# A change to a kernel

A Trainium2 kernel in Tile. Each change is traced through the code before it is run; then its result is given, and at the end why.

## The inputs

From the reference program:

~~~python
D_MODEL = 1024
BATCH = 1
SEQ = 512
DEPTH = 2
RET_HEAD_DIM = 128
RET_WIDTH = D_MODEL // 2
RET_HEADS = RET_WIDTH // RET_HEAD_DIM
HGRN_HEAD_DIM = 128
HGRN_WIDTH = D_MODEL - RET_WIDTH
HGRN_HEADS = HGRN_WIDTH // HGRN_HEAD_DIM
MIX_WIDTH = RET_WIDTH + HGRN_WIDTH
IN_WIDTHS = [RET_WIDTH] * 4 + [HGRN_WIDTH] * 5
IN_COLS = sum(IN_WIDTHS)
RET_CHUNK = 128
HGRN_CHUNK = 64
ROPE_BASE = 10000.0
N_EXPERTS = 16
CAPACITY_FACTOR = 2
EXPERT_FF = 1024
NORM_EPS = 1e-6
kernel_name = "hymba_style_retention_hgrn2_expert_choice_encoder"
_drawn_inputs = setup_inputs
def setup_inputs(seed: int = 0) -> dict:
    key = jax.random.key(seed)
    ks = jax.random.split(key, 14)
    f32 = jnp.float32
    x = jax.random.normal(ks[0], (BATCH, SEQ, D_MODEL), f32)
    norm1_g = 1.0 + 0.02 * jax.random.normal(ks[1], (DEPTH, D_MODEL), f32)
    w_in = jax.random.normal(ks[2], (DEPTH, D_MODEL, IN_COLS), f32) * D_MODEL ** -0.5
    ret_norm_g = 1.0 + 0.02 * jax.random.normal(ks[3], (DEPTH, RET_WIDTH), f32)
    hgrn_norm_g = 1.0 + 0.02 * jax.random.normal(ks[4], (DEPTH, HGRN_WIDTH), f32)
    w_out = jax.random.normal(ks[5], (DEPTH, MIX_WIDTH, D_MODEL), f32) * MIX_WIDTH ** -0.5
    lower_bounds = 0.1 * jax.random.normal(ks[6], (DEPTH, HGRN_WIDTH), f32)
    norm2_g = 1.0 + 0.02 * jax.random.normal(ks[7], (DEPTH, D_MODEL), f32)
    w_router = jax.random.normal(ks[8], (DEPTH, D_MODEL, N_EXPERTS), f32) * D_MODEL ** -0.5
    w_gate = jax.random.normal(ks[9], (DEPTH, N_EXPERTS, D_MODEL, EXPERT_FF), f32) * D_MODEL ** -0.5
    w_up = jax.random.normal(ks[10], (DEPTH, N_EXPERTS, D_MODEL, EXPERT_FF), f32) * D_MODEL ** -0.5
    w_down = jax.random.normal(ks[11], (DEPTH, N_EXPERTS, EXPERT_FF, D_MODEL), f32) * EXPERT_FF ** -0.5
    final_norm_g = 1.0 + 0.02 * jax.random.normal(ks[12], (D_MODEL,), f32)
    return {"x": x, "norm1_g": norm1_g, "w_in": w_in, "ret_norm_g": ret_norm_g,
            "hgrn_norm_g": hgrn_norm_g, "w_out": w_out, "lower_bounds": lower_bounds,
            "norm2_g": norm2_g, "w_router": w_router, "w_gate": w_gate, "w_up": w_up,
            "w_down": w_down, "final_norm_g": final_norm_g}
def setup_inputs(seed=0):
    import zlib
    import numpy as np
    out = dict(_drawn_inputs(seed))
    spreads = {}
    factors = {'ret_norm_g': 8.966,
     'hgrn_norm_g': 8.664,
     'lower_bounds': 7.022,
     'final_norm_g': 8.324,
     'norm2_g': 4.857}
    for name, (base, spread) in spreads.items():
        noise = np.random.default_rng([zlib.crc32(name.encode()), seed]).standard_normal(out[name].shape)
        drawn = base * np.exp(spread * noise) if base else spread * noise
        out[name] = __import__('jax').numpy.asarray(drawn.astype(out[name].dtype))
    for name, factor in factors.items():
        out[name] = (out[name] * factor).astype(out[name].dtype)
    return out
~~~

## The kernel

This version passes the check below. Parts that the changes do not touch are left out, as marked.

~~~python
from collections import deque
from contextlib import ExitStack
import numpy as np
import concourse.bass as bass
import concourse.tile as tile
from concourse import mybir
F32 = mybir.dt.float32
F32R = mybir.dt.float32r
BF = mybir.dt.bfloat16
U8 = mybir.dt.uint8
AF = mybir.ActivationFunctionType
OP = mybir.AluOpType
P = 128
S = 512
D = 1024
NT = S // P
ND = D // P
NH = 4
DEPTH = 2
NE = 16
CAP = 64
EPS = 1e-6
LEVELS = (2, 4, 8, 16, 32, 64)
N_SLOTS = 22
PIECES = ((0, 512), (512, 256), (768, 256))
# ... lines 26 to 56 left out
class Kernel:
    def __init__(self, ctx, tc, a, out, depth=DEPTH, dump=None):
        self.tc, self.nc, self.a, self.out = tc, tc.nc, a, out
        self.depth, self.dump = depth, dump or {}
        pool = lambda name, bufs, **k: ctx.enter_context(tc.tile_pool(name=name, bufs=bufs, **k))
# ... lines 62 to 64 left out
        self.t4 = pool("t4", 6)
# ... lines 66 to 74 left out
    def slot(self, shape, dt=F32):
        if not self.free:
            raise MemoryError(f"no slot: {[t.name for _, t in self.owner.values()]} {list(self.loaded)}")
        i = self.free.popleft()
        self.n += 1
        t = self.sp.tile([P] + list(shape), dt, tag=f"s{i}", name=f"s{i}_{self.n}")
        self.owner[id(t)] = (i, t)
        return t
    def put(self, *tiles):
        for t in tiles:
            i, _ = self.owner.pop(id(t))
            self.free.append(i)
    def tmp2(self, dt=F32, shape=(512,)):
        self.n += 1
        return self.t2.tile([P] + list(shape), dt, tag="t2", name=f"t2_{self.n}")
    def tmp4(self, shape=(1024,), dt=F32):
        self.n += 1
        return self.t4.tile([P] + list(shape), dt, tag="t4", name=f"t4_{self.n}")
    def small(self, shape, dt=F32, tag=None, bufs=None):
        self.n += 1
        tag = tag or "sm" + "x".join(map(str, shape))
        return self.sm.tile([P] + list(shape), dt, tag=tag, name=f"sm_{self.n}", bufs=bufs)
    def pj(self):
        self.n += 1
        return self.ps.tile([P, 512], F32, tag="pj", name=f"pj_{self.n}", bufs=4)
    def pb(self):
        self.n += 1
        return self.ps.tile([P, 512], F32, tag="pb", name=f"pb_{self.n}", bufs=4)
# ... lines 103 to 139 left out
    def pump(self, until=None, ahead=99, kinds=None):
        while self.wq:
            if until is None:
                if not self.free or self.early() >= self.EARLY or kinds and self.wq[0][0][0] not in kinds or \
                        sum(1 for k in self.loaded if not kinds or k[0] in kinds) >= ahead:
                    return
            key = self.wq[0][0]
            self.load(*self.wq.popleft())
            if key == until:
                return
    def load(self, key, src, shape):
        t = self.slot(shape)
        for i, part in enumerate(src if isinstance(src, list) else [src]):
            dst = t[:, i] if isinstance(src, list) else t
            self.nc.sync.dma_start(dst if len(part.shape) > 2 or isinstance(src, list) else dst.rearrange("p k c -> p (k c)"), part)
        self.loaded[key] = t
    def early(self):
        return sum(1 for k in self.loaded if k[1] > self.layer)
    def take(self, key):
        if key not in self.loaded:
            self.pump(until=key)
        return self.loaded.pop(key)
    def consts(self):
        nc, a, cp = self.nc, self.a, self.cp
        self.rows = self.tmp2(shape=(P,))[:16]
        nc.sync.dma_start(self.rows, a["norm1_g"].rearrange("l (h p) -> (l h) p", p=P))
        self.ident = cp.tile([P, P], F32, name="ident")
        nc.sync.dma_start(self.ident, a["ident"])
        self.eps = cp.tile([P, 1], F32, name="eps")
        nc.vector.memset(self.eps, EPS)
        self.root()
        self.pick = cp.tile([P, 2, NH + 32], F32, name="pick")
        nc.vector.memset(self.pick, 0.0)
        for i, x in enumerate((1.0, 0.25)):
            nc.vector.memset(self.pick[:, i, NH:NH + 1], x)
    def norm_gain(self):
        nc = self.nc
        pt = self.pb()
        nc.tensor.transpose(pt[:, :16], self.rows, self.ident[:16, :16])
        self.cols1 = self.cp.tile([P, 16], F32, name="cols1")
        nc.vector.tensor_copy(self.cols1, pt[:, :16])
    def const_rows(self):
        self.rows = self.tmp2(shape=(P,))[:24]
        for i, nm in enumerate(("ret_norm_g", "hgrn_norm_g", "lower_bounds")):
            self.nc.sync.dma_start(self.rows[8 * i:8 * i + 8], self.a[nm].rearrange("l (h p) -> (l h) p", p=P))
        self.rows2 = self.tmp2(shape=(2 * P,))[:8]
        self.nc.sync.dma_start(self.rows2, self.a["norm2_g"].rearrange("l (j p) -> (l j) p", p=2 * P))
    def more_consts(self):
        nc, a, cp = self.nc, self.a, self.cp
        q = nc.gpsimd
        pt = self.pb()
        nc.tensor.transpose(pt[:, :24], self.rows, self.ident[:24, :24])
        for i in range(2):
            nc.tensor.transpose(pt[:, 24 + 8 * i:32 + 8 * i], self.rows2[:, self.apart(0, i)], self.ident[:8, :8])
        self.cols = cp.tile([P, 40], F32, name="cols")
        nc.vector.tensor_copy(self.cols[:, :24], pt[:, :24])
        nc.vector.tensor_copy(self.cols[:, 24:].rearrange("p (j two) -> p two j", two=2),
                              pt[:, 24:40].rearrange("p (two j) -> p two j", two=2))
        self.lmask = cp.tile([P, len(LEVELS), P], U8, name="lmask")
        lm = self.tmp4([len(LEVELS), P])
        q.dma_start(lm, a["lmask"])
        nc.gpsimd.tensor_copy(self.lmask, lm)
        for nm, shape in (("slots", [CAP]), ("sel", [NH + 1 + NT]), ("two", [P]), ("fold", [NE]), ("dec_k", [NH, 2])):
            t = cp.tile([P] + shape, F32, name=nm)
            setattr(self, nm, t)
            q.dma_start(t, a[nm])
        turns = self.tmp2(shape=(P + 2,))
        nc.gpsimd.memset(turns, 0.0)
        nc.gpsimd.memset(self.view(turns, 1, [[2, P // 2 + 1]]), 1.0)
        self.parity = cp.tile([P, P + 2], F32R, name="parity")
        nc.gpsimd.tensor_copy(self.parity, turns)
        self.selR = cp.tile([P, NH + 1], F32R, name="selR")
        nc.gpsimd.tensor_copy(self.selR, self.sel[:, :NH + 1])
        u = self.tmp2(shape=(P,))
        q.dma_start(u, a["upto"])
        self.upto, self.all = cp.tile([P, P], BF, name="upto"), cp.tile([P, P], BF, name="all")
        nc.gpsimd.tensor_copy(self.upto, u)
        nc.gpsimd.memset(self.all, 1.0)
        self.lower_bound()
    def lower_bound(self):
        nc, cp = self.nc, self.cp
        lb = cp.tile([P, 8, 4], F32, name="lbwork")
        l0, l1 = self.cols[:, 16:20], self.cols[:, 20:24]
        v = nc.vector
        v.tensor_tensor(lb[:, 0], l0, l1, op=OP.max)
        v.tensor_tensor(lb[:, 1], l0, lb[:, 0], op=OP.subtract)
        v.tensor_tensor(lb[:, 2], l1, lb[:, 0], op=OP.subtract)
        nc.scalar.activation(lb[:, 1:3], lb[:, 1:3], AF.Exp)
        v.tensor_tensor(lb[:, 3], lb[:, 1], lb[:, 2], op=OP.add)
# ... lines 229 to 231 left out
        v.tensor_tensor(lb[:, 5], lb[:, 1], lb[:, 2], op=OP.add)
        v.tensor_tensor(lb[:, 6], lb[:, 5], lb[:, 1], op=OP.subtract)
        v.tensor_scalar(lb[:, 7], lb[:, 6], -1.0, 1.0, op0=OP.mult, op1=OP.add)
        self.lb, self.omlb = lb[:, 6], lb[:, 7]
    @staticmethod
    def apart(lo, k):
        at = lo + k // 2 * 2 * P + k % 2
        return slice(at, at + 2 * P - 1, 2)
    def view(self, t, off, dims):
        return bass.AP(tensor=t.tensor, offset=t.offset + off, ap=[list(t.ap[0])] + [list(d) for d in dims])
    def squares(self, tt, part, lo, n, engine):
        nc = self.nc
        hv, s = self.h[tt // 2][:, tt % 2, lo:lo + n], self.ss[:, part, tt:tt + 1]
        junk = self.tmp2(BF)[:, :n]
        if engine is nc.scalar:
            nc.scalar.activation(junk, hv, AF.Square, accum_out=s)
        else:
            nc.vector.scalar_tensor_tensor(junk, hv, 1.0, hv, op0=OP.mult, op1=OP.mult, accum_out=s)
    def new_squares(self):
        self.ss = self.small([3, NT], tag="ss", bufs=2)
    def root(self):
        self.nc.scalar.activation(self.small([1], tag="root", bufs=1), self.eps, AF.Sqrt)
    def idle(self, n):
        pt, x = self.pb(), self.picked[0][0].rearrange("p t c -> p (t c)")
        for _ in range(n):
            self.nc.tensor.matmul(pt, lhsT=x[:, :P], rhs=x[:, :512], start=True, stop=True)
    def rstd(self, a, b):
        r = self.small([NT], tag="r")[:, a:b]
        for _ in self.rstd_steps(a, b, r):
            pass
        return r
    def rstd_steps(self, a, b, out):
        nc, v = self.nc, self.nc.vector
        w = self.small([3, NT], tag="rstd")[:, :, a:b]
        v.scalar_tensor_tensor(w[:, 0], self.ss[:, 0, a:b], D * EPS, self.ss[:, 1, a:b], op0=OP.add, op1=OP.add)
        nc.scalar.activation(w[:, 1], w[:, 0], AF.Sqrt, scale=1.0 / D)
        yield
        v.reciprocal(w[:, 1], w[:, 1])
        v.tensor_tensor(w[:, 2], w[:, 1], w[:, 1], op=OP.mult)
        v.scalar_tensor_tensor(w[:, 2], w[:, 2], -0.5 / D, w[:, 0], op0=OP.mult, op1=OP.mult)
        v.scalar_tensor_tensor(out, w[:, 2], 1.5, w[:, 1], op0=OP.add, op1=OP.mult)
    def load_h(self, src):
        self.h = [self.slot([2, D]) for _ in range(2)]
        for tt in range(NT):
            self.nc.sync.dma_start(self.h[tt // 2][:, tt % 2], src[:, tt])
    def begin(self, l):
        self.mix_layer, self.nsplit, self.parts, self.wo = l, 0, {}, {}
        self.turned = {}
    def turn_in(self, ks, banks):
        for tt in range(NT):
            for k, pt in zip(ks, banks):
                self.nc.tensor.transpose(pt[:, tt * P:(tt + 1) * P], self.h[tt // 2][:, tt % 2, k * P:(k + 1) * P],
                                         self.ident)
        self.turned.update(zip(ks, banks))
    def gain1(self, k):
        return self.cols1[:, 8 * self.mix_layer + k:8 * self.mix_layer + k + 1]
    def evacuate_turned(self, k, x, engine):
        if engine is self.nc.scalar:
            engine.activation(x, self.turned[k], AF.Copy, scale=self.gain1(k))
        else:
            engine.tensor_scalar(x, self.turned[k], self.gain1(k), None, op0=OP.mult)
        self.turned[k] = (x,)
    def norm1(self, l):
        nc, v = self.nc, self.nc.vector
        if l == 0:
            self.begin(0)
            self.new_squares()
            self.norm_gain()
            banks = [self.pj() for _ in range(4)] + [self.pb() for _ in range(4)]
            self.turn_in(range(ND), banks)
            for tt in range(NT):
                self.squares(tt, 0, 0, 512, nc.scalar)
                self.squares(tt, 1, 512, 512, v)
        r = self.rstd(0, NT)
        if l > 0:
            self.evacuate_turned(6, self.xg[:, 2], v)
            for t in self.h:
                nc.gpsimd.dma_start(self.hd[:, 2 * self.h.index(t):2 * self.h.index(t) + 2], t)
        self.put(*self.h)
        if l > 0:
            self.split(0)
        self.evacuate_turned(0, self.tmp2(), nc.scalar)
        if l == 0:
            self.split(0)
        pr = self.pj()
        for tt in range(NT):
            nc.tensor.matmul(pr[:, tt * P:(tt + 1) * P], lhsT=r[:, tt:tt + 1].to_broadcast([P, P]), rhs=self.ident,
                             start=True, stop=True)
        rb = self.tmp2()
# ... lines 321 to 323 left out
        for k in range(ND):
            H, L = self.xH[k // 4][:, k % 4], self.xL[k // 4][:, k % 4]
            t = self.turned.pop(k)
            if k % 2 == 0:
                pair = self.tmp4([2, S])
            x = pair[:, k % 2]
            if isinstance(t, tuple):
# ... lines 331 to 334 left out
            if k == 0:
                nc.scalar.activation(rb, pr, AF.Copy)
                v.tensor_tensor(L, x, H, op=OP.subtract)
                if l > 0:
                    self.evacuate_turned(7, self.xg[:, 3], v)
                continue
            if late:
                v.tensor_tensor(*late, op=OP.subtract)
                late = None
            if k % 2:
                nc.gpsimd.tensor_tensor(L, x, H, op=OP.subtract)
            else:
                late = L, x, H
# ... lines 348 to 351 left out
    WAITS, RATE = (1, 1, 2), 0.7
    EARLY = 5
    COSTS = (1.2, 1.3, 0.65, 1.9)
    BUDGET = (1.0, 1.2, 1.0, 0.9, 2.2, 1.3)
    GROUPS = (4, 5, 6, 7, 0, 1, 2, 3, 8)
    def split(self, upto):
        nc = self.nc
        while self.nsplit <= min(upto, 4 * len(self.GROUPS) - 1):
            i = self.nsplit
            self.nsplit += 1
# ... lines 362 to 367 left out
            nc.scalar.activation(wh, src, AF.Copy)
            e = nc.gpsimd if self.GROUPS[i // 4] in (7, 2) and i % 2 or i == 0 else nc.vector
            e.tensor_tensor(low, src, wh, op=OP.subtract)
            self.parts[i] = part
            if jj:
                self.put(self.raw)
    def proj(self, n, natural, evacuate):
        nc = self.nc
        pg = [self.pj() for _ in range(4)]
        for q in range(4):
            self.split(4 * n + q + 1)
            part = self.parts.pop(4 * n + q)
            wh, low = part[:, 0], part[:, 1]
            order = [(c, k2) for k2 in range(2) for c in range(4)] if n == 0 and q < 3 else \
                [(c, k2) for c in range(4) for k2 in range(2)]
            for i, (c, k2) in enumerate(order):
                cs = slice(c * P, (c + 1) * P)
                k = 2 * q + k2
                H, L = wh[:, k2], low[:, k2]
# ... lines 387 to 389 left out
                else:
                    ops = ((H[:, cs], xh), (L[:, cs], xh), (H[:, cs], xl))
                for m, (lhsT, rhs) in enumerate(ops):
                    nc.tensor.matmul(pg[c], lhsT=lhsT, rhs=rhs, start=(k == 0 and m == 0), stop=(k == ND - 1 and m == 2))
                if k == ND - 1:
                    evacuate(c, pg[c])
# ... lines 396 to 399 left out
    def forget(self, l, d, c, ps):
        nc = self.nc
        F, K = self.F[c // 2][:, c % 2, d], self.K[c // 2][:, c % 2, d]
        nc.scalar.activation(F, ps, AF.Sigmoid)
        nc.scalar.activation(K, ps, AF.Sigmoid, scale=-1.0)
        if l > 0:
            lb, om = self.lb[:, c:c + 1], self.omlb[:, c:c + 1]
            nc.vector.tensor_scalar(F, F, om, lb, op0=OP.mult, op1=OP.add)
            nc.vector.tensor_scalar(K, K, om, None, op0=OP.mult)
    def silu_q(self, c, ps):
        nc = self.nc
        if c == 0:
            self.q = self.slot([NH, S])
        sg = self.tmp2()
        nc.scalar.activation(sg, ps, AF.Sigmoid)
        nc.vector.scalar_tensor_tensor(self.q[:, c], ps, P ** -0.5, sg, op0=OP.mult, op1=OP.mult)
    def copy_out(self, name, c, ps):
        if c == 0:
            setattr(self, name, self.slot([NT, 512]))
        self.nc.scalar.activation(getattr(self, name)[:, c], ps, AF.Copy)
    def gate_out(self, name, row, c, ps):
        nc = self.nc
        if c == 0:
            setattr(self, name, self.slot([NH, S]))
        sg = self.tmp2()
        nc.scalar.activation(sg, ps, AF.Sigmoid)
        nc.vector.scalar_tensor_tensor(getattr(self, name)[:, c], ps, self.cols[:, row + c:row + c + 1], sg,
                                       op0=OP.mult, op1=OP.mult)
    def rotate(self, name, c, ps):
        nc = self.nc
        if c == 0:
            setattr(self, name, self.slot([NH, S]))
        dst = getattr(self, name)[:, c]
        sw = self.tmp2()
        nc.scalar.activation(sw[0:64], ps[64:128], AF.Copy)
        nc.scalar.activation(sw[64:128], ps[0:64], AF.Copy)
        nc.vector.tensor_tensor(dst, ps, self.rope[:, 0], op=OP.mult)
        nc.gpsimd.tensor_tensor(sw, sw, self.rope[:, 1], op=OP.mult)
        self.add_late(dst, sw)
    def add_late(self, *sums):
        if self.left:
            dst, x = self.left
            self.nc.vector.tensor_tensor(dst, dst, x, op=OP.add)
        self.left = sums
    def level_keys(self, kt, k0, m):
        kv = kt.rearrange("p (j two i) -> p j two i", two=2, i=m)
        for e in range(2):
            src = k0[:, 1 - e].rearrange("p (j two i) -> p j two i", two=2, i=m)[:, :, e]
            self.nc.scalar.activation(kv[:, :, e], src, AF.Copy)
        return kt
    def hgrn_pair(self, hp):
        nc, v = self.nc, self.nc.vector
        heads = (2 * hp, 2 * hp + 1)
        F, K = self.F[hp], self.K[hp]
        Q = self.slot([2, 2, S])
# ... lines 455 to 481 left out
        X = {}
# ... lines 483 to 515 left out
        W = {}
# ... lines 517 to 554 left out
    def tile_outputs(self, W, val, c, AT, qb, qf):
        nc = self.nc
        po = self.pb()
        for b in range(NT):
            ops = [(val[:, b, c * P:(c + 1) * P], AT[:, b])]
            if b > 0:
                ops.append((W[3][:, b - 1], qf[:, (b - 1) * P:b * P]))
            if b < NT - 1:
                ops.append((W[2][:, b], qb[:, b * P:(b + 1) * P]))
            for i, (lhsT, rhs) in enumerate(ops):
                nc.tensor.matmul(po[:, b * P:(b + 1) * P], lhsT=lhsT, rhs=rhs, start=(i == 0), stop=(i == len(ops) - 1))
        return po
    def hgrn(self):
        for hp in range(2):
            yield from self.hgrn_pair(hp)
        self.put(self.q, self.v2)
# ... lines 571 to 592 left out
    def row(self, r):
        pt = self.pb()
        col = self.selR[:, r:r + 1].to_broadcast([P, P])
        for x in self.rH, self.rL:
            self.nc.tensor.matmul(pt, lhsT=col, rhs=x, start=(x is self.rH), stop=(x is self.rL))
        return pt
    def retention(self):
# ... lines 600 to 605 left out
        W, X, AT = {}, {}, {}
        def keys(c):
            sc, pk = self.pb().rearrange("p (b t) -> p b t", b=NT), self.pb().rearrange("p (b t) -> p b t", b=NT)
            X[c] = self.slot([4, 3, P])
            W[c], AT[c] = [X[c][:, i] for i in range(4)], self.tmp2(shape=(NT, P))
            for b in range(NT):
                bs = slice(b * P, (b + 1) * P)
                nc.tensor.transpose(pk[:, b], self.rk[:, c, bs], self.ident)
                nc.tensor.matmul(sc[:, b], lhsT=self.rk[:, c, bs], rhs=self.rq[:, c, bs], start=True, stop=True)
            for d in range(2):
                nc.scalar.activation(W[c][d], pk[:, 1 - d:4 - d], AF.Copy, scale=self.dec_k[:, c, 1 - d:2 - d])
            nc.vector.tensor_tensor(AT[c], sc, dec_in[:, c, None].to_broadcast([P, NT, P]), op=OP.mult)
        def states(c):
            g = float((1.0 - 2.0 ** (-5.0 - c)) ** P)
            self.states(W[c], self.rv, c, lambda d, b: g)
            q = self.rq[:, c].rearrange("p (b t) -> p b t", b=NT)
            for d in range(2):
                nc.gpsimd.tensor_tensor(W[c][d], q[:, d:d + 3], dec_q[:, c, 1 - d, None].to_broadcast([P, 3, P]),
                                        op=OP.mult)
        def out(c):
            zb, zf = (W[c][d].rearrange("p b t -> p (b t)") for d in range(2))
            po = self.tile_outputs(W[c], self.rv, c, AT[c], zb, zf)
            nc.scalar.activation(self.ro[:, c], po, AF.Copy)
            self.rsq[c] = AT[c].rearrange("p b t -> p (b t)")
            nc.scalar.activation(self.rsq[c], po, AF.Square)
            self.put(X[c])
        for c in range(NH):
            sq = self.hsq if c == 0 else self.tmp2()
            nc.gpsimd.tensor_tensor(sq, self.oh[:, c], self.oh[:, c], op=OP.mult)
            if c > 0:
                nc.gpsimd.tensor_tensor(self.hsq, self.hsq, sq, op=OP.add)
        for c in range(NH + 1):
            if c < NH:
# ... lines 639 to 647 left out
    def mixed(self, k, x):
        for H, L, i in zip(self.mH, self.mL, (0, 2 * P)):
            yield H[:, k], L[:, k], x[:, i:i + 2 * P]
    def norms(self):
# ... lines 652 to 654 left out
        for c in range(NH):
# ... lines 656 to 658 left out
            for H, L, x in self.mixed(c, o):
                nc.scalar.activation(H, x, AF.Copy)
                nc.gpsimd.tensor_tensor(L, x, H, op=OP.subtract)
            yield 1.3
        self.put(self.ro, self.rg)
# ... lines 664 to 667 left out
    def mix_out(self, row, c, ps):
        nc = self.nc
        o = self.oh[:, c]
        sg, w = self.tmp2(), self.tmp2()
        nc.scalar.activation(sg, ps, AF.Sigmoid)
        nc.vector.scalar_tensor_tensor(w, ps, self.cols[:, row + c:row + c + 1], sg, op0=OP.mult, op1=OP.mult)
        nc.vector.tensor_tensor(o, o, w, op=OP.mult)
        for i in (c - 1, c) if c == NH - 1 else (c - 1,):
            if i >= 0:
                for H, L, x in self.mixed(NH + i, self.oh[:, i]):
                    nc.scalar.activation(H, x, AF.Copy)
                    nc.vector.tensor_tensor(L, x, H, op=OP.subtract)
    def wout_split(self, l):
        nc = self.nc
        for f in range(2):
            for j in range(2):
                raw = self.take(("out", l, f, j))
                wh, low = self.slot([4, 512], F32R), self.slot([4, 512], F32R)
                for i in range(2):
                    part = slice(2 * i, 2 * i + 2)
                    nc.scalar.activation(wh[:, part], raw[:, part], AF.Copy)
                    (nc.vector if i or f > j else nc.gpsimd).tensor_tensor(low[:, part], raw[:, part], wh[:, part], op=OP.subtract)
                    yield 0.6
                self.put(raw)
                self.wo[f, j] = (wh, low)
    def lead(self, gen, side=None, budget=0.0):
        credit = 0.0
        for _ in gen:
            self.pump(ahead=2, kinds=("in", "out"))
            credit += budget
            while side is not None and credit > 0.0:
                cost = next(side, None)
                if cost is None:
                    break
                credit -= cost
    def mixer(self, l):
        nc = self.nc
        self.norm1(l)
        self.rope = self.tmp4([2, S])
        nc.sync.dma_start(self.rope, self.a["rope"])
        if l == 0:
            self.const_rows()
        self.lead(self.proj(0, False, self.silu_q))
        if l == 0:
            self.more_consts()
        self.F = [self.slot([2, 2, S]) for _ in range(2)]
        self.K = [self.slot([2, 2, S]) for _ in range(2)]
        for n, d in ((1, 1), (2, 0)):
            self.lead(self.proj(n, False, lambda c, ps: self.forget(l, d, c, ps)))
        self.oh = None
        self.hsq = self.t2.tile([P, S], F32, name=f"hsq{l}", tag="tn", bufs=1)
        hg = self.hgrn()
        B = self.BUDGET
        self.lead(self.proj(3, True, lambda c, ps: self.copy_out("v2", c, ps)), hg, B[0])
        self.left = ()
        for n, nm in ((4, "rq"), (5, "rk")):
            self.lead(self.proj(n, False, lambda c, ps: self.rotate(nm, c, ps)), hg, B[n - 3])
        self.add_late()
        self.lead(self.proj(6, True, lambda c, ps: self.copy_out("rv", c, ps)), hg, B[3])
        wo = self.wout_split(l)
        def eighth():
            yield from hg
            yield from self.retention()
            for _ in range(4):
                yield next(wo)
        side = eighth()
        self.lead(self.proj(7, False, lambda c, ps: self.gate_out("rg", 4 * l, c, ps)), side, B[4])
        for _ in side:
            pass
        def ninth():
            yield from self.norms()
            yield from wo
        side = ninth()
        self.lead(self.proj(8, False, lambda c, ps: self.mix_out(8 + 4 * l, c, ps)), side, B[5])
        for _ in side:
            pass
# ... lines 744 to 748 left out
    def output(self, l):
# ... lines 750 to 754 left out
        self.aff = self.t2.tile([P, S], F32, tag="tn", name=f"rows{l}", bufs=1)[:NE]
        self.picked = {}
        best = self.small([2 * CAP + P], tag="best", bufs=1)[:NE]
        self.best = best[:, :CAP + P], best[:, CAP + P:]
        work, self.later, self.hT = deque(), deque(), {}
        def step(credit):
            while work and next(work[0], True):
                work.popleft()
            while self.later and credit > 0.0:
                cost = self.search()
                if cost is None:
                    self.later.popleft()
                else:
                    credit -= cost
            return min(credit, 0.0)
        credit = 0.0
        for tt, f in [(tt, f) for tt in range(NT) for f in range(2)]:
            ts, fs = slice(tt % 2 * P, (tt % 2 + 1) * P), slice(f * 512, (f + 1) * 512)
            po = self.pj()
            for k in range(ND):
                H, L = (w[:, k % 4] for w in self.wo[f, k // 4])
                xh, xl = (m[tt // 2][:, k, ts] for m in (mH, mL))
                for i, (x, w) in enumerate(((xh, H), (xh, L), (xl, H))):
                    nc.tensor.matmul(po, lhsT=x, rhs=w, start=(k == 0 and i == 0), stop=(k == ND - 1 and i == 2))
                if k > 0:
                    credit = step(credit + (self.RATE if k < 7 else 0))
                if tt == NT - 1 and k % 4 == 3:
                    self.put(*self.wo[f, k // 4])
                    self.pump()
            if f and tt % 2:
                self.put(mH[tt // 2], mL[tt // 2])
                self.pump()
            hv = self.h[tt // 2][:, tt % 2, fs]
            nc.vector.tensor_tensor(hv, hv, po, op=OP.add)
            self.squares(tt, f, f * 512, 512, nc.scalar)
            if tt == NT - 1 and f == 0:
                self.parted(0)
            if tt == NT - 1 and f:
                self.idle(8)
            work.append(self.turn(tt, f))
            if f:
                work.append(self.affinity(tt))
        while work or self.later:
            step(0.6)
    def turn(self, tt, f):
        nc = self.nc
        if tt not in self.hT:
            self.hT[tt] = self.tmp4([ND, P])
        pt = self.pb()
        for k in range(4):
            nc.tensor.transpose(pt[:, k * P:(k + 1) * P],
                                self.h[tt // 2][:, tt % 2, self.apart(4 * f * P, k)], self.ident)
        nc.scalar.activation(self.hT[tt][:, 4 * f:4 * f + 4], pt.rearrange("p (k t) -> p k t", k=4), AF.Copy)
        yield
    def router_weights(self, l):
        nc = self.nc
        self.g2 = self.cols[:, 24 + 8 * l:32 + 8 * l]
        raw = self.tmp2(shape=(ND, NE))
        nc.gpsimd.dma_start(raw.rearrange("p (j k) e -> p j (k e)", k=2),
                            self.a["w_router"][l].rearrange("(j p k) e -> p j (k e)", p=P, k=2))
        self.wr = self.small([ND, 32], tag="wr", bufs=1)
        nc.gpsimd.memset(self.wr, 0.0)
        nc.gpsimd.tensor_tensor(self.wr[:, :, :NE], raw, self.g2[:, :, None].to_broadcast([P, ND, NE]), op=OP.mult)
    def affinity(self, tt):
        nc, v = self.nc, self.nc.vector
        r = self.ra[:, tt, 0:1]
        last = tt == NT - 1
        for _ in self.rstd_steps(tt, tt + 1, r):
            if last:
                nc.scalar.activation(self.small([1], tag="root", bufs=1), self.eps, AF.Exp)
                self.search()
            for _ in range(0 if last else self.WAITS[0]):
                yield
        pt = self.pb()[:, :P]
        for k in range(ND):
            g = k % 4
            nc.tensor.matmul(pt[32 * g:32 * g + 32], lhsT=self.wr[:, k], rhs=self.hT[tt][:, k], start=(k < 4), stop=(k >= 4))
        lt = self.tmp2(shape=(P,))
        if last:
            v.tensor_copy(lt, pt)
        else:
            nc.scalar.activation(lt, pt, AF.Copy)
        if tt < NT - 1:
            yield
        pl = self.pb()[:, :NE]
        nc.tensor.matmul(pl, lhsT=lt, rhs=self.fold, start=True, stop=True)
        if last:
            self.idle(6)
            self.search()
        mx = self.small([2], tag="mx")
        v.tensor_reduce(mx[:, 0:1], pl, axis=mybir.AxisListType.X, op=OP.max)
        v.tensor_scalar(mx[:, 0:1], mx[:, 0:1], r, -1.0, op0=OP.mult, op1=OP.mult)
        a = self.affN[:, tt]
        nc.scalar.activation(a, pl, AF.Exp, scale=r, bias=mx[:, 0:1], accum_out=mx[:, 1:2])
        if last:
            self.search()
        else:
            self.root()
            for _ in range(self.WAITS[1]):
                yield
        v.reciprocal(mx[:, 1:2], mx[:, 1:2])
        v.tensor_scalar(a, a, mx[:, 1:2], None, op0=OP.mult)
        if last:
            self.search()
        for _ in range(0 if last else self.WAITS[2]):
            yield
        pt = self.pb()[:NE, :P]
        nc.tensor.transpose(pt, a, self.ident)
        if last:
            self.idle(16)
        best = self.best
        if tt == 2:
            nc.scalar.activation(best[0][:, CAP:], pt, AF.Copy)
        if tt == 3:
            self.later.append(self.largest(best[0][:, :CAP], pt))
            yield
        nc.scalar.activation(self.aff[:, tt * P:(tt + 1) * P], pt, AF.Copy)
        if tt == 1:
            self.later.append(self.largest(best[0][:, :CAP], self.aff[:, :2 * P]))
        elif tt == 2:
            self.later.append(self.largest(best[1], best[0]))
    def search(self):
        return next(self.later[0], None) if self.later else None
    def largest(self, dst, src):
        v = self.nc.vector
        w = self.tmp2()[:NE, :src.shape[1]]
        for i in range(CAP // 8):
            m8 = dst[:, 8 * i:8 * i + 8]
            v.max(m8, src)
            if i < CAP // 8 - 1:
                v.match_replace(w, m8, src, -1.0)
            src = w
            yield 0.25 + src.shape[1] / 400
    def select(self, l):
        nc, v = self.nc, self.nc.vector
        best = self.best
        a, b = best[1], best[0][:, :CAP]
        last = self.small([1], tag="last", bufs=1)[:NE]
        v.tensor_tensor(a, a, self.view(b, CAP - 1, [[-1, CAP]]), op=OP.max)
        v.tensor_reduce(last, a, axis=mybir.AxisListType.X, op=OP.min)
        pt = self.pb()[:, :NE]
        nc.tensor.transpose(pt, last.to_broadcast([NE, P]), self.ident[:NE, :NE])
        G = self.small([2, NT, NE], BF, tag="G", bufs=1)
        edge = pt[:, None, :].to_broadcast([P, NT, NE])
        v.tensor_tensor(G[:, 0], self.affN, edge, op=OP.is_gt)
        v.tensor_tensor(G[:, 1], self.affN, edge, op=OP.is_equal)
        pc = self.pb()[:, :2 * NT * NE].rearrange("p (a t e) -> p a t e", a=2, t=NT)
        mm = lambda o, w, x, start=False, stop=False: nc.tensor.matmul(o, lhsT=w, rhs=x, start=start, stop=stop)
        mm(pc, self.upto, G, start=True)
        for t in range(NT - 1):
            mm(pc[:, :, t + 1:], self.all, G[:, :, t, None].to_broadcast([P, 2, NT - 1 - t, NE]))
        for t in range(NT):
            mm(pc[:, 1], self.all, G[:, 0, t, None].to_broadcast([P, NT, NE]), stop=(t == NT - 1))
        self.idle(4)
        pos = self.small([2, NT, NE], tag="posN", bufs=1)
        v.tensor_tensor(pos, G, pc, op=OP.mult)
        self.posN = pos[:, 0]
        v.scalar_tensor_tensor(self.posN, pos[:, 0], -1.0, pos[:, 1], op0=OP.add, op1=OP.add)
    def parted(self, u):
        H, L = (self.tmp4([NT, 2 * P], dt=F32R) for _ in range(2))
        for i, h in enumerate(self.h):
            x, ts = h[:, :, u * 2 * P:(u + 1) * 2 * P], slice(2 * i, 2 * i + 2)
            self.nc.scalar.activation(H[:, ts], x, AF.Copy)
            self.nc.vector.tensor_tensor(L[:, ts], x, H[:, ts], op=OP.subtract)
        self.picked[u] = H, L
    def gather(self, g):
        nc, v = self.nc, self.nc.vector
        oh = self.tmp4([NT, 2 * P], dt=F32R)
        self.oh[g] = oh
        for tt in range(NT):
            v.tensor_tensor(oh[:, tt].rearrange("p (e c) -> p e c", c=CAP), self.slots[:, None, :].to_broadcast([P, 4, CAP]),
                            self.posN[:, tt, 4 * g:4 * g + 4, None].to_broadcast([P, 4, CAP]), op=OP.is_equal)
        yield
        if g > 0:
            for u in range(2):
                self.parted(u)
                yield
            self.put(self.xe)
            self.xe = self.slot([ND, 2 * P])
        xe = self.xe
        for u in range(4):
            for ks in ((0,), (1,)) if u == g == 0 else ((2 * u, 2 * u + 1),):
                pt = self.pb()[:, :len(ks) * 2 * P].rearrange("p (k c) -> p k c", c=2 * P)
                for i, k in enumerate(ks):
                    for tt in range(NT):
                        for x in self.picked[u]:
                            nc.tensor.matmul(pt[:, i], lhsT=x[:, tt, k % 2::2], rhs=oh[:, tt], start=(tt == 0 and x is self.picked[u][0]),
                                             stop=(tt == NT - 1 and x is self.picked[u][1]))
                for i, k in enumerate(ks):
                    nc.scalar.activation(xe[:, k], pt[:, i], AF.Copy, scale=self.g2[:, k:k + 1])
                if k == 1 and g == 0:
                    self.parted(1)
                if k % 2 and u < 2:
                    self.parted(u + 2)
                yield
    def factors(self, q):
        nc = self.nc
        pg = self.pb()[:, :2]
        oh = self.oh[q // 2].bitcast(F32)
        for e in range(2):
# ... lines 955 to 962 left out
    def where(self, q):
        nc = self.nc
        pt = self.pb()
        oh = self.oh[q // 2].bitcast(F32)
        for tt in range(NT):
            nc.tensor.transpose(pt[:, tt * P:(tt + 1) * P], oh[:, tt, q % 2 * P:q % 2 * P + P], self.ident)
        ohT = self.tmp2(F32R)
        nc.scalar.activation(ohT, pt, AF.Copy)
        return ohT
    def expert_pair(self, l, q, gather, before):
        nc, v = self.nc, self.nc.vector
        final = q == NE // 2 - 1
        at = q % 2 * P
        pg = [self.pj() for _ in range(4)]
        for j in range(4):
            apart = q == j == 0
            for i in range(4 if apart else 2):
                n = i % 2
                nm = ("w_gate", "w_up")[n]
                if apart:
                    W = [self.take((nm, l, -1, i // 2))]
                    ks = [(i // 2, [W[0][:, e] for e in range(2)])]
                else:
                    W = [self.take((nm, l, 2 * q + e, j)) for e in range(2)]
                    ks = [(2 * j + k2, [w[:, k2] for w in W]) for k2 in range(2)]
                for k, w in ks:
                    for f in range(2):
                        for e in range(2):
                            nc.tensor.matmul(pg[n + 2 * f][e * CAP:(e + 1) * CAP], lhsT=self.xe[:, k, at + e * CAP:at + (e + 1) * CAP],
                                             rhs=w[e][:, f * 512:(f + 1) * 512], start=(k == 0), stop=(k == ND - 1))
                self.put(*W)
                if q == 1 and j == n == 0:
                    self.acc = [self.slot([2, D]) for _ in range(2)]
                self.pump()
                if q == n == 0 and (j > 0 or i > 0):
                    next(self.first, None)
            if j < 1 + q % 2:
# ... lines 1000 to 1005 left out
            if j > 0:
                next(gather, None)
        hid = self.tmp4()
        for f in range(2):
            hv = hid[:, f * 512:(f + 1) * 512]
# ... lines 1011 to 1014 left out
        for _ in gather:
            pass
        for _ in before:
            pass
        if final:
            self.put(self.xe)
            self.pump()
        hT = self.tmp4([ND, P])
        for f in range(2):
            pt = self.pb()
            for k in range(4):
                cols = slice((4 * f + k) * P, (4 * f + k + 1) * P) if final else self.apart(4 * f * P, k)
                nc.tensor.transpose(pt[:, k * P:(k + 1) * P], hid[:, cols], self.ident)
            nc.scalar.activation(hT[:, 4 * f:4 * f + 4], pt.rearrange("p (k c) -> p k c", k=4), AF.Copy)
        yH, yL = [], []
        def weigh(lo, n, py):
            if lo == 0:
                yH.append(self.tmp4(dt=F32R))
                yL.append(self.tmp4(dt=F32R))
            cs = slice(lo, lo + n)
            nc.scalar.activation(yH[0][:, cs], py, AF.Copy, scale=gate)
            v.scalar_tensor_tensor(yL[0][:, cs], py, gate, yH[0][:, cs], op0=OP.mult, op1=OP.subtract)
        def spread(tt, lo, n):
            cs = slice(lo, lo + n)
            pc = self.pb()[:, :n]
            for y in yH[0], yL[0]:
                nc.tensor.matmul(pc, lhsT=ohT[:, tt * P:(tt + 1) * P], rhs=y[:, cs], start=(y is yH[0]), stop=(y is yL[0]))
            dst = (self.h if q >= NE // 2 - 2 else self.acc)[tt // 2][:, tt % 2, cs]
            if q == 0:
                nc.scalar.activation(dst, pc, AF.Copy)
            else:
                v.tensor_tensor(dst, dst, pc, op=OP.add)
        def rest():
            for tt in range(NT):
                for f in range(2):
                    spread(tt, f * 512, 512)
                    yield
        if final:
            last = l == self.depth - 1
            if last:
                self.final_gain()
            else:
# ... lines 1057 to 1060 left out
            for i, (lo, n) in enumerate(PIECES):
                py = self.pb()[:, :n]
                m = 1024 // n
                for j in range(ND // m):
                    W = self.take(("w_down", l, i, j))
                    for k2 in range(m):
                        k = m * j + k2
                        for e in range(2):
                            nc.tensor.matmul(py[e * CAP:(e + 1) * CAP], lhsT=hT[:, k, e * CAP:(e + 1) * CAP],
                                             rhs=W[:, e, k2], start=(k == 0), stop=(k == ND - 1))
                    self.put(W)
                    self.pump()
                    if i > 0 and j == 0:
                        for tt in range(NT):
                            spread(tt, *PIECES[i - 1])
                            self.squares(tt, i - 1, *PIECES[i - 1], nc.scalar)
                            if last and i == 1:
                                nc.gpsimd.tensor_tensor(self.ys[tt // 2][:, tt % 2, :PIECES[0][1]], self.h[tt // 2][:, tt % 2, :PIECES[0][1]],
                                                        self.gf[:, :PIECES[0][1]], op=OP.mult)
                weigh(lo, n, py)
            v.tensor_tensor(self.ss[:, 0], self.ss[:, 0], self.ss[:, 1], op=OP.add)
            if not last:
                self.turn_pieces(1)
            pc = [self.pb()[:, :n] for _ in range(NT)]
            for y in yH[0], yL[0]:
                for tt in range(NT):
                    nc.tensor.matmul(pc[tt], lhsT=ohT[:, tt * P:(tt + 1) * P], rhs=y[:, lo:], start=(y is yH[0]), stop=(y is yL[0]))
            for tt in range(NT):
                dst = self.h[tt // 2][:, tt % 2, lo:]
                v.tensor_tensor(dst, dst, pc[tt], op=OP.add)
                self.squares(tt, 1, lo, n, nc.scalar if tt < NT - 1 else v)
            if not last:
                self.turn_pieces(0)
                self.turn_pieces(2)
            return iter(())
        py = [self.pb() for _ in range(2)]
        for j in range(4):
            W = [self.take(("w_down", l, 2 * q + e, j)) for e in range(2)]
            for k2 in range(2):
                k = 2 * j + k2
                for f in range(2):
                    for e in range(2):
                        nc.tensor.matmul(py[f][e * CAP:(e + 1) * CAP], lhsT=hT[:, k, e * CAP:(e + 1) * CAP],
                                         rhs=W[e][:, k2, f * 512:(f + 1) * 512], start=(k == 0), stop=(k == ND - 1))
            self.put(*W)
            self.pump()
        if q == NE // 2 - 2:
            for tt in range(NT):
                hv = self.h[tt // 2][:, tt % 2]
                nc.gpsimd.tensor_tensor(hv, hv, self.acc[tt // 2][:, tt % 2], op=OP.add)
            self.put(*self.acc)
            self.pump()
        for f in range(2):
            weigh(f * 512, 512, py[f])
        return rest()
    def turn_pieces(self, i):
        lo, n = PIECES[i]
        ks = range(lo // P, (lo + n) // P)
        self.turn_in(ks, [(self.pj if i else self.pb)() for k in ks])
        if i == 1:
            for k in ks:
                self.evacuate_turned(k, self.xg[:, k % 4], self.nc.scalar)
    def ffn(self, l):
        self.select(l)
        self.oh = {}
        self.first = self.gather(0)
        for _ in range(3):
            next(self.first)
        rest = iter(())
        n = NE // 2
        for q in range(n):
            rest = self.expert_pair(l, q, self.gather(q // 2 + 1) if q % 2 and q + 1 < n else iter(()), rest)
    def final_gain(self):
        self.gf = self.slot([2, D])[:, 0]
        row = self.a["final_norm_g"]
        self.nc.gpsimd.dma_start(self.gf, bass.AP(tensor=row.tensor, offset=row.offset, ap=[[0, P], [1, D]]))
        self.ys = [self.slot([2, D]) for _ in range(2)]
    def final(self):
        nc = self.nc
        out = self.out.rearrange("b (t p) d -> p (b t) d", p=P)
        n = PIECES[0][1]
        for b in range(0, NT, 2):
            r = self.rstd(b, b + 2)
            for tt in (b, b + 1):
                y, h = self.ys[tt // 2][:, tt % 2], self.h[tt // 2][:, tt % 2]
                rt = r[:, tt - b:tt - b + 1]
                nc.scalar.activation(y[:, :n], y[:, :n], AF.Copy, scale=rt)
                nc.vector.scalar_tensor_tensor(y[:, n:], h[:, n:], rt, self.gf[:, n:], op0=OP.mult, op1=OP.mult)
                nc.sync.dma_start(out[:, tt], y)
    def body(self):
        self.plan()
        self.xv = self.a["x"].rearrange("b (t p) d -> p (b t) d", p=P)
        self.hd = self.dp.tile([S, D], F32, name="hd").rearrange("(t p) d -> p t d", p=P)
# ... lines 1154 to 1156 left out
        for l in range(self.depth):
            self.layer = l
            self.mixer(l)
            if "mix" in self.dump and l == self.depth - 1:
                self.final_gain()
                for tt in range(NT):
                    nc = self.nc
                    nc.gpsimd.tensor_tensor(self.ys[tt // 2][:, tt % 2, :512], self.h[tt // 2][:, tt % 2, :512],
                                            self.gf[:, :512], op=OP.mult)
                break
            self.ffn(l)
        self.final()
_INS = ["x", "norm1_g", "w_in", "ret_norm_g", "hgrn_norm_g", "w_out", "lower_bounds", "norm2_g", "w_router",
        "w_gate", "w_up", "w_down", "final_norm_g"]
def body(tc, a, out, **kw):
    with ExitStack() as ctx:
        k = Kernel(ctx, tc, a, out, **kw)
        ctx.enter_context(tc.manual_schedule())
        k.body()
def kernel(**inputs):
    import concourse.bacc as bacc
    from concourse.bass_utils import run_bass_kernel_spmd
    nc = bacc.Bacc("TRN2", target_bir_lowering=False, num_devices=1, dynamic_dma_scratch_size=4096)
    host = {n: np.ascontiguousarray(inputs[n]) for n in _INS}
    host.update(shape_constants())
    arrays, aps = {}, {}
    for n, v in host.items():
        arrays[f"in_{n}_dram"] = v
        aps[n] = nc.dram_tensor(f"in_{n}_dram", v.shape, mybir.dt.from_np(v.dtype), kind="ExternalInput").ap()
    out = nc.dram_tensor("out_0_dram", (1, S, D), F32, kind="ExternalOutput").ap()
# ... lines 1187 to 1191 left out
~~~

## The check

Each version is built for the chip and then run in the instruction-level simulator with its race detector on. The run must end, and the outputs must be finite and agree with the reference within bounds. A version can fail by a data race, a semaphore race, a deadlock, NaN or inf, wrong values, a read of memory that it has not written, or a refusal by the build. The simulator fills memory that was never written with NaN and refuses most reads of bytes that still belong to an earlier tile. Tile gives a tile its slot at its first write; tiles of one tag take their slots in the order in which the code first writes them, while other ready work may be reordered; a deadlock over slots is found when the kernel is built.

## Change 1, to the kernel above

~~~diff
--- before.py
+++ after.py
@@ -277,11 +277,11 @@
     def begin(self, l):
         self.mix_layer, self.nsplit, self.parts, self.wo = l, 0, {}, {}
         self.turned = {}
-    def turn_in(self, ks, banks):
-        for tt in range(NT):
-            for k, pt in zip(ks, banks):
-                self.nc.tensor.transpose(pt[:, tt * P:(tt + 1) * P], self.h[tt // 2][:, tt % 2, k * P:(k + 1) * P],
-                                         self.ident)
+    def turn_in(self, ks, banks, by_bank=False):
+        order = [(tt, i) for tt in range(NT) for i in range(len(ks))]
+        for tt, i in sorted(order, key=lambda x: x[1]) if by_bank else order:
+            self.nc.tensor.transpose(banks[i][:, tt * P:(tt + 1) * P],
+                                     self.h[tt // 2][:, tt % 2, ks[i] * P:(ks[i] + 1) * P], self.ident)
         self.turned.update(zip(ks, banks))
     def gain1(self, k):
         return self.cols1[:, 8 * self.mix_layer + k:8 * self.mix_layer + k + 1]
@@ -777,7 +777,7 @@
                 for i, (x, w) in enumerate(((xh, H), (xh, L), (xl, H))):
                     nc.tensor.matmul(po, lhsT=x, rhs=w, start=(k == 0 and i == 0), stop=(k == ND - 1 and i == 2))
                 if k > 0:
-                    credit = step(credit + (self.RATE if k < 7 else 0))
+                    credit = step(credit + (self.RATE if k < (6 if tt == NT - 1 and f else 7) else 0))
                 if tt == NT - 1 and k % 4 == 3:
                     self.put(*self.wo[f, k // 4])
                     self.pump()
@@ -787,10 +787,10 @@
             hv = self.h[tt // 2][:, tt % 2, fs]
             nc.vector.tensor_tensor(hv, hv, po, op=OP.add)
             self.squares(tt, f, f * 512, 512, nc.scalar)
-            if tt == NT - 1 and f == 0:
-                self.parted(0)
+            if tt >= NT // 2 and f == 0:
+                self.parted(0, (tt - NT // 2,))
             if tt == NT - 1 and f:
-                self.idle(8)
+                self.idle(4)
             work.append(self.turn(tt, f))
             if f:
                 work.append(self.affinity(tt))
@@ -839,7 +839,7 @@
         pl = self.pb()[:, :NE]
         nc.tensor.matmul(pl, lhsT=lt, rhs=self.fold, start=True, stop=True)
         if last:
-            self.idle(6)
+            self.idle(4)
             self.search()
         mx = self.small([2], tag="mx")
         v.tensor_reduce(mx[:, 0:1], pl, axis=mybir.AxisListType.X, op=OP.max)
@@ -861,7 +861,7 @@
         pt = self.pb()[:NE, :P]
         nc.tensor.transpose(pt, a, self.ident)
         if last:
-            self.idle(16)
+            self.idle(15)
         best = self.best
         if tt == 2:
             nc.scalar.activation(best[0][:, CAP:], pt, AF.Copy)
@@ -905,18 +905,19 @@
             mm(pc[:, :, t + 1:], self.all, G[:, :, t, None].to_broadcast([P, 2, NT - 1 - t, NE]))
         for t in range(NT):
             mm(pc[:, 1], self.all, G[:, 0, t, None].to_broadcast([P, NT, NE]), stop=(t == NT - 1))
-        self.idle(4)
+        self.idle(2)
         pos = self.small([2, NT, NE], tag="posN", bufs=1)
         v.tensor_tensor(pos, G, pc, op=OP.mult)
         self.posN = pos[:, 0]
         v.scalar_tensor_tensor(self.posN, pos[:, 0], -1.0, pos[:, 1], op0=OP.add, op1=OP.add)
-    def parted(self, u):
-        H, L = (self.tmp4([NT, 2 * P], dt=F32R) for _ in range(2))
-        for i, h in enumerate(self.h):
-            x, ts = h[:, :, u * 2 * P:(u + 1) * 2 * P], slice(2 * i, 2 * i + 2)
+    def parted(self, u, tiles=(0, 1)):
+        if u not in self.picked:
+            self.picked[u] = [self.tmp4([NT, 2 * P], dt=F32R) for _ in range(2)]
+        H, L = self.picked[u]
+        for i in tiles:
+            x, ts = self.h[i][:, :, u * 2 * P:(u + 1) * 2 * P], slice(2 * i, 2 * i + 2)
             self.nc.scalar.activation(H[:, ts], x, AF.Copy)
             self.nc.vector.tensor_tensor(L[:, ts], x, H[:, ts], op=OP.subtract)
-        self.picked[u] = H, L
     def gather(self, g):
         nc, v = self.nc, self.nc.vector
         oh = self.tmp4([NT, 2 * P], dt=F32R)
@@ -1085,12 +1086,13 @@
             for y in yH[0], yL[0]:
                 for tt in range(NT):
                     nc.tensor.matmul(pc[tt], lhsT=ohT[:, tt * P:(tt + 1) * P], rhs=y[:, lo:], start=(y is yH[0]), stop=(y is yL[0]))
+            if not last:
+                self.turn_pieces(0)
             for tt in range(NT):
                 dst = self.h[tt // 2][:, tt % 2, lo:]
                 v.tensor_tensor(dst, dst, pc[tt], op=OP.add)
                 self.squares(tt, 1, lo, n, nc.scalar if tt < NT - 1 else v)
             if not last:
-                self.turn_pieces(0)
                 self.turn_pieces(2)
             return iter(())
         py = [self.pb() for _ in range(2)]
@@ -1116,7 +1118,7 @@
     def turn_pieces(self, i):
         lo, n = PIECES[i]
         ks = range(lo // P, (lo + n) // P)
-        self.turn_in(ks, [(self.pj if i else self.pb)() for k in ks])
+        self.turn_in(ks, [(self.pb if i == 2 else self.pj)() for k in ks], by_bank=i == 0)
         if i == 1:
             for k in ks:
                 self.evacuate_turned(k, self.xg[:, k % 4], self.nc.scalar)
~~~

### Trace

1. The hunks, in order.
 - `turn_in`: gains `by_bank`; indexes `banks[i]` and `ks[i]`; order over (tt, i).
 - `output`: for the last (tt, f), the credit stops at k < 6. `parted(0, (tt - NT // 2,))` now runs at tt = 2 and tt = 3 with f = 0. `idle(8)` becomes `idle(4)`.
 - `affinity`: `idle(6)` becomes 4 and `idle(16)` becomes 15. `select`: `idle(4)` becomes 2.
 - `parted`: takes two "t4" tiles only if `u not in self.picked`, and fills only `tiles`.
 - `expert_pair`, final, not last layer: `turn_pieces(0)` moves ahead of the adds on columns 768 to 1023.
 - `turn_pieces`: pieces 0 and 1 use "pj", piece 2 uses "pb"; piece 0 goes bank by bank.

2. `turn_in`. With `by_bank=False` the order is tt outer, i inner, as in the old nested loops. With `by_bank=True` the sort by `x[1]` is stable, so the order is i = 0 with tt 0..3, then i = 1, and so on. `ks` is a range in both callers, so `ks[i]` is legal. Each transpose fills its own 128 columns of a 512-column bank and none accumulates. Nothing changes but the order.

3. Moved `turn_pieces(0)`: are columns 0..511 of h final there? `PIECES[0]` is (0, 512). Its `spread` runs for all four tt at i = 1, j = 0. The later writes are `PIECES[1]` at i = 2 (512..767) and the adds at `lo:` = 768. The transposes read k = 0..3, columns 0..511, after the writes to them. Those bytes are settled.

4. "pj" slots, four. `turn_pieces(1)` takes two (k = 4, 5), and `evacuate_turned(..., self.nc.scalar)` follows at once, so both are freed by ScalarE instructions coded earlier. `turn_pieces(0)` then takes four. The adds between need only `pc`, which is "pb". `turn_pieces(2)` takes two "pb" slots, freed by the VectorE adds on `pc[0]` and `pc[1]`, which are coded before it. No cycle here.

5. Does `pr = self.pj()` in `norm1(1)` find a slot, now that banks 0..3 fill all of "pj"? `self.evacuate_turned(0, self.tmp2(), nc.scalar)` is coded before `pr`, and it is the last reader of bank 0. The `split(0)` before it uses no PSUM in its printed lines. Layer 0 has the same layout, since its first four banks are `self.pj()`. Bank 0 is free for `pr`. The lines reading banks 1..3 are left out (331 to 334).

6. `parted` data in `output`. At tt = 2, f = 0 the call has tiles (0,): it reads `h[0]` columns 0..255, both rows of which were added at tt = 0 and 1, f = 0. At tt = 3, f = 0 it reads `h[1]`, whose rows tt = 2 and 3 just got their f = 0 add. `slice(2 * i, 2 * i + 2)` gives 0..1 and 2..3, so the tile is complete. `idle(4)` comes at tt = 3, f = 1 and reads `picked[0][0]` afterwards. The smaller idle counts write only a scratch bank. The credit change only delays generator work, and the final `while work or self.later` loop drains it.

7. "t4" in `output`: `hT[0]`, `hT[1]`, H0, L0, `hT[2]`, `hT[3]`, six tiles in the six slots of `pool("t4", 6)`. The printed earlier users (`rope`, `lm`, `pair`) have their readers coded before. Six fit.

8. Who calls `parted` again? `gather(0)`: after u = 0, k = 1 come `self.parted(1)` and `self.parted(u + 2)` = `parted(2)`; after u = 1 comes `parted(3)`. `gather(g > 0)`: `for u in range(2): self.parted(u)`, then `parted(2)` and `parted(3)`. In the old code each call took two fresh tiles and ended with `self.picked[u] = H, L`.
 The new code takes tiles only when u is absent. The only printed reset is `self.picked = {}` in `output`, once per layer. `gather` and `ffn` are printed in full and contain none.

9. What does that do to lifetimes? H0 and L0 are first written in `output` at tt = 2. Their last access used to be the u = 0 matmuls of `gather(0)`. Now `gather(1)` writes them again through `parted(0)` and reads them, as do `gather(2)` and `gather(3)`. A slot is released after all accessors of its tile, so H0 and L0 hold two slots until `gather(3)`. The same holds for u = 1, 2, 3, making eight long-lived tiles against six slots, before any `oh`, `hid`, `hT` or `yH`.

10. Slots by hand in `gather(0)`. The router's `hT` tiles are done. Held:
 - H0, L0: slots 1 and 2, until `gather(3)`.
 - `oh[0]`: slot 3, read by the u loop and by `where` for q = 0 and 1.
 - At u = 0, k = 1, `parted(1)`: H1 and L1 take slots 4 and 5, until `gather(3)`.
 - Then `parted(2)`: H2 takes slot 6 with its ScalarE copy. L2 needs a seventh slot at its VectorE subtract.

 Could one be freed? H0, L0, H1, L1 and H2 all have accesses in `gather(1)`..`gather(3)`. `oh[0]` is still read by the u = 1..3 matmuls of `gather(0)`, and u = 2 reads L2. So L2 waits on accesses that stand behind it.

11. Is the later rewrite really behind it? `parted(0)` in `gather(1)` issues its VectorE `tensor_tensor(L[:, ts], ...)` after L2's first write on the same engine. `gather(1)` is made at q = 1, after `self.first` of `gather(0)` has been advanced for the experts of q = 0, which need all of `xe`. `tc.manual_schedule()` in `body` keeps each engine's instructions in the order written. The wait is circular: L2 needs a slot from tiles whose last access needs L2's work. Even past that point, H3 and L3 have no slot either.

12. Could an unprinted line clear `picked`? The cuts in `expert_pair` that q = 0 reaches (1000 to 1005, 1011 to 1014) come only after `gather(0)` has been advanced past the point above: `ffn` calls `next(self.first)` three times. The first next yields after `oh`, the second after k = 0, and the third runs k = 1 with `parted(1)` and `parted(2)`. A removal there would lie after L2's allocation. It could still end H0's life early, but no printed line does so, and the verdict rests on the printed lines.

13. Weighing. The PSUM moves and the split `parted(0)` hold. The cached tiles in `parted` stretch eight "t4" tiles over all four gathers with six slots, and `oh[0]` holds one of the six, so the seventh live tile, L2 in `gather(0)`, can never get a slot on any schedule. The forecast is a deadlock over slots, found when the kernel is built.

Verdict before the run: it deadlocks (chance of passing: 4 in 100).

### Result

The version deadlocked.

~~~text
DeadlockException: Deadlock detected!
Tile t4_389_2821 (needed by I-2823, InstTensorTensor from kernel.py::920) is waiting for a slot of tag 't4' of pool 't4' (bufs=6); all of that tag's slots are held by t4_333_2493, t4_334_2494, t4_383_2789, t4_386_2814, t4_387_2815, t4_388_2820.
Tile s4_404_2918 (needed by I-2919, InstDMACopy from kernel.py::154) is waiting for a slot of tag 's4' of pool 'slots' (bufs=1); all of that tag's slots are held by s4_297_2255.
If the tiles on a line above must be live at the same time, raise bufs= for their tag or give some of them another tag.
  line 1189, in kernel: with tile.TileContext(nc) as tc:
~~~

## Trying a fix

Step 10 found it: t4_389 is L2 at the subtract of I-2823. Holders t4_333 and t4_334 are H0 and L0, t4_383 is `oh[0]`, t4_386 and t4_387 are H1 and L1, t4_388 is H2. The `slots` line likely follows from that stall.

~~~diff
--- before.py
+++ after.py
@@ -912,5 +912,5 @@
         v.scalar_tensor_tensor(self.posN, pos[:, 0], -1.0, pos[:, 1], op0=OP.add, op1=OP.add)
     def parted(self, u, tiles=(0, 1)):
-        if u not in self.picked:
+        if tiles[0] == 0:
             self.picked[u] = [self.tmp4([NT, 2 * P], dt=F32R) for _ in range(2)]
         H, L = self.picked[u]
~~~

Whole calls and the (0,) call take fresh tiles; only the (1,) call reuses the pair. H0 and L0 then end with the u = 0 matmuls of `gather(0)`, so L2 and H3 find slots, and H1 and L1 free one for L3. The peak is again six. What remains is the earlier place of H0 and L0 among the router's tiles and the moved PSUM banks, whose readers are partly unprinted; steps 4, 5 and 7 count these as fitting. Chance of passing: 90 in 100.

The patched version passed the check.

The run confirms that with fresh tiles per whole call the build finds slots and the simulated results hold; the patched version was not run on a chip. The patch cures the fault and gives up only the reuse of tiles between gathers; the split fill of u = 0 stays. By the printed lines, emptying `self.picked` before each gather's first `parted` call would be another place; it was not tried. The smaller idle counts and the moved transposes were not tested alone.

## Why change 1 failed

The rule, from the code and the message, is that a tile keeps its slot until its last access, and tag "t4" has six slots. Before the change each call of `parted` took fresh tiles and ended with `self.picked[u] = H, L`, so the last access of H0 and L0 was in the u = 0 matmuls, issued before `parted(2)`. With `if u not in self.picked`, the later gathers write and read H0 and L0 again, so both still hold slots when `parted(2)` in `gather(0)` needs one for L2.

On a chip. The build stops while the instructions are being ordered, so no program exists and nothing reaches a chip.

The trace in hindsight. Step 10 decided it, resting on steps 8 and 9.

Step 5 rested partly on left-out lines in `norm1` and `split`, and step 12 on the cuts in `expert_pair`; the first result settles step 12's doubt, since no hidden line freed `picked` in time. It did not settle steps 3 to 5, as that build stopped before a run. The patched version keeps the moved transposes and their tags and passed, which bears those steps out for the check. The trace did not foresee the s4 wait, likely a consequence.

To carry over. When a change makes a helper reuse a stored tile instead of allocating a fresh one on each call, find the last access of that tile over all later callers, and count the tiles of its tag live at each first write against `bufs`.
